# A change to a kernel

A Trainium2 kernel in raw Bass for eight cores. Each change is traced through the code before it is run; then its result is given, and at the end why.

## The inputs

From the reference program:

~~~python
D_MODEL = 1024
BATCH = 8
SEQ = 4096
DEPTH = 1
CHUNK = 64
SUB = 16
N_SUB = CHUNK // SUB
HG_DK = 128
HG_HEADS = D_MODEL // HG_DK
HG_DV = D_MODEL // HG_HEADS
HG_WIDTH = HG_HEADS * HG_DK
HG_VWIDTH = HG_HEADS * HG_DV
CONV_WIDTH = D_MODEL
CONV_TAPS = 31
FFN_HIDDEN = -(-8 * D_MODEL // (3 * 256)) * 256
DEEPNORM_ALPHA = (2 * DEPTH) ** 0.25
DEEPNORM_BETA = (8 * DEPTH) ** -0.25
LN_EPS = 1e-5
IN_WIDTH = 2 * HG_WIDTH + 2 * HG_VWIDTH + 2 * CONV_WIDTH + 2 * D_MODEL
IN_SPLITS = [HG_WIDTH,
             2 * HG_WIDTH,
             2 * HG_WIDTH + HG_VWIDTH,
             2 * HG_WIDTH + 2 * HG_VWIDTH,
             2 * HG_WIDTH + 2 * HG_VWIDTH + CONV_WIDTH,
             2 * HG_WIDTH + 2 * HG_VWIDTH + 2 * CONV_WIDTH,
             2 * HG_WIDTH + 2 * HG_VWIDTH + 2 * CONV_WIDTH + D_MODEL]
kernel_name = "hgrn2_conformer_conv_gated_hybrid"
def setup_inputs(seed: int = 0) -> dict:
    key = jax.random.key(seed)
    ks = jax.random.split(key, 20)
    f32 = jnp.float32
    def nrm(k, shape, scale):
        return jax.random.normal(k, shape, f32) * scale
    return {
        "x": jax.random.normal(ks[0], (BATCH, SEQ, D_MODEL), f32),
        "w_in": nrm(ks[1], (DEPTH, D_MODEL, IN_WIDTH), D_MODEL ** -0.5),
        "lb_param": nrm(ks[2], (DEPTH + 1, HG_WIDTH), 0.1),
        "hg_norm_g": 1.0 + nrm(ks[3], (DEPTH, HG_DV), 0.01),
        "w_hg_out": nrm(ks[4], (DEPTH, HG_VWIDTH, D_MODEL), HG_VWIDTH ** -0.5),
        "conv_w": nrm(ks[5], (DEPTH, CONV_TAPS, CONV_WIDTH), CONV_TAPS ** -0.5),
        "conv_b": nrm(ks[6], (DEPTH, CONV_WIDTH), 0.01),
        "conv_ln_g": 1.0 + nrm(ks[7], (DEPTH, CONV_WIDTH), 0.01),
        "conv_ln_b": nrm(ks[8], (DEPTH, CONV_WIDTH), 0.01),
        "w_conv_out": nrm(ks[9], (DEPTH, CONV_WIDTH, D_MODEL), CONV_WIDTH ** -0.5),
        "w_out": nrm(ks[10], (DEPTH, D_MODEL, D_MODEL), D_MODEL ** -0.5 * DEEPNORM_BETA),
        "ln1_g": 1.0 + nrm(ks[11], (DEPTH, D_MODEL), 0.01),
        "ln1_b": nrm(ks[12], (DEPTH, D_MODEL), 0.01),
        "w_ffn_in": nrm(ks[13], (DEPTH, D_MODEL, 2 * FFN_HIDDEN), D_MODEL ** -0.5),
        "w_ffn_out": nrm(ks[14], (DEPTH, FFN_HIDDEN, D_MODEL), FFN_HIDDEN ** -0.5 * DEEPNORM_BETA),
        "ln2_g": 1.0 + nrm(ks[15], (DEPTH, D_MODEL), 0.01),
        "ln2_b": nrm(ks[16], (DEPTH, D_MODEL), 0.01),
    }
~~~

## The kernel

This version passes the check below. Parts that the changes do not touch are left out, as marked.

~~~python
import numpy as np
from contextlib import ExitStack
import concourse.bass as bass
import concourse.mybir as mybir
from concourse.bass_utils import run_bass_kernel_spmd
F32 = mybir.dt.float32
BF16 = mybir.dt.bfloat16
AF = mybir.ActivationFunctionType
ALU = mybir.AluOpType
D = 1024
NH = 8
FFN = 2816
NJJ = FFN // 128
TAPS = 31
IN_W = 8192
ALPHA = 2.0 ** 0.25
LN_EPS = 1e-5
RMS_EPS = LN_EPS * 128.0
N_CORES = 8
SEQ = 4096
TS = 512
NST = SEQ // TS
GRAN = 256
ACT_SETS = {AF.Tanh: "A", AF.Silu: "A", AF.Ln: "B", AF.Exp: "B", AF.Sigmoid: "C"}
XLAT = 0.40
ACT_PEN = 2.6
ACT_HOLD = 0.0
DMA_RATE = 220000.0
class Prog:
    ENGS = ("pe", "act", "dve", "pool", "sp")
    SAME_SYNC = ("act", "dve", "pool")
    def __init__(self):
        self.ops = []
        self.lastw = {}
        self.readers = {}
        self.dsem_count = {}
        self.dsem_last = {}
        self.epoch = 0
    def add(self, eng, fn, reads=(), writes=(), dsem=None, dur=0.3, lat=0.0, tbl=None, nbytes=0, after=()):
        i = len(self.ops)
        deps = set(after)
        for r in reads:
            w = self.lastw.get(r)
            if w is not None:
                deps.add(w)
        for w_ in writes:
            lw = self.lastw.get(w_)
            if lw is not None:
                deps.add(lw)
            deps.update(self.readers.get(w_, ()))
        for r in reads:
            self.readers.setdefault(r, []).append(i)
        for w_ in writes:
            self.lastw[w_] = i
            self.readers[w_] = []
        deps.discard(i)
        op = dict(eng=eng, fn=fn, deps=deps, dsem=dsem, sig=False, dval=None, ep=self.epoch,
                  dur=dur, lat=lat, tbl=tbl, nbytes=nbytes)
        if dsem is not None:
            if dsem in self.dsem_last:
                deps.add(self.dsem_last[dsem])
            self.dsem_last[dsem] = i
            self.dsem_count[dsem] = self.dsem_count.get(dsem, 0) + 16
            op["dval"] = self.dsem_count[dsem]
        self.ops.append(op)
        return i
    def list_schedule(self):
        ops = self.ops
        n = len(ops)
        body = [i for i in range(n) if ops[i]["fn"] is not None]
        tailops = [i for i in range(n) if ops[i]["fn"] is None]
        succ = [[] for _ in range(n)]
        indeg = [0] * n
        for i in body:
            for d in ops[i]["deps"]:
                succ[d].append(i)
                indeg[i] += 1
        blev = [0.0] * n
        for i in reversed(body):
            m = 0.0
            for j in succ[i]:
                if blev[j] > m:
                    m = blev[j]
            op = ops[i]
            blev[i] = m + op["dur"] + op["lat"] + op["nbytes"] / DMA_RATE
        ready_t = [0.0] * n
        finish = [0.0] * n
        eng_free = {e: 0.0 for e in self.ENGS}
        dma_free = 0.0
        cur_tbl = None
        ready = {e: [] for e in self.ENGS}
        for i in body:
            if indeg[i] == 0:
                ready[ops[i]["eng"]].append(i)
        order = []
        left = len(body)
        while left:
            best = None
            for e in self.ENGS:
                lst = ready[e]
                if not lst:
                    continue
                if e == "act":
                    t_e = max(eng_free[e], min([ready_t[i] + (
                        ACT_HOLD if ops[i]["tbl"] not in (None, cur_tbl) else 0.0) for i in lst]))
                else:
                    t_e = max(eng_free[e], min([ready_t[i] for i in lst]))
                if best is None or t_e < best[0]:
                    best = (t_e, e)
            t_e, e = best
            lst = ready[e]
            cands = [i for i in lst if ready_t[i] <= t_e + 1e-9]
            if e == "act":
                now = [i for i in cands if ops[i]["tbl"] in (None, cur_tbl)]
                cands = now or cands
                i = max(cands, key=lambda q: (blev[q] - (ACT_PEN if (ops[q]["tbl"] not in (None, cur_tbl)) else 0.0), -q))
            else:
                i = max(cands, key=lambda q: (blev[q], -q))
            lst.remove(i)
            op = ops[i]
            dur = op["dur"]
            if e == "act" and op["tbl"] is not None and op["tbl"] != cur_tbl:
                dur += 1.3
                cur_tbl = op["tbl"]
            eng_free[e] = t_e + dur
            if op["dsem"] is not None:
                dma_free = max(dma_free, t_e + dur) + op["nbytes"] / DMA_RATE
                finish[i] = dma_free + op["lat"]
            else:
                finish[i] = t_e + dur + op["lat"]
            order.append(i)
            left -= 1
            for j in succ[i]:
                indeg[j] -= 1
                lat = 0.0 if ops[j]["eng"] == e and op["dsem"] is None else XLAT
                if finish[i] + lat > ready_t[j]:
                    ready_t[j] = finish[i] + lat
                if indeg[j] == 0:
                    ready[ops[j]["eng"]].append(j)
        order += tailops
        remap = {old: new for new, old in enumerate(order)}
        newops = [ops[i] for i in order]
        for op in newops:
            op["deps"] = {remap[d] for d in op["deps"]}
        self.ops = newops
        self.est_makespan = max(finish) if finish else 0.0
    def finalize(self):
        ops = self.ops
        for op in ops:
            keep = set()
            latest = {}
            for d in op["deps"]:
                dop = ops[d]
                if dop["dsem"] is not None:
                    keep.add(d)
                elif dop["eng"] != op["eng"] or op["eng"] in self.SAME_SYNC:
                    if d > latest.get(dop["eng"], -1):
                        latest[dop["eng"]] = d
            for d in latest.values():
                ops[d]["sig"] = True
                keep.add(d)
            op["deps"] = keep
        cnt = {}
        for op in ops:
            if op["dsem"] is None and op["sig"]:
                k = (op["eng"], op["ep"])
                cnt[k] = cnt.get(k, 0) + 1
                op["sval"] = cnt[k]
        self.max_sval = max(cnt.values()) if cnt else 0
        waited = {e: {} for e in self.ENGS}
        for op in ops:
            need = {}
            for d in op["deps"]:
                dop = ops[d]
                if dop["dsem"] is not None:
# ... lines 176 to 182 left out
            for key, val in need.items():
                if val > w.get(key, 0):
                    w[key] = val
                    waits.append((key, val))
            op["waits"] = waits
    def emit(self, block, esems, dsems):
        handles = {"pe": block.tensor, "act": block.scalar, "dve": block.vector,
                   "pool": block.gpsimd, "sp": block.sync}
        for ename in self.ENGS:
# ... lines 192 to 194 left out
            def body(eng, myops=myops, ename=ename):
                for op in myops:
                    for (kind, k), val in op["waits"]:
                        eng.wait_ge(dsems[k] if kind == "d" else esems[k], val)
                    if op["fn"] is None:
                        continue
                    inst = op["fn"](eng)
                    if op["dsem"] is not None:
                        inst.then_inc(dsems[op["dsem"]], 16)
                    elif op["sig"]:
                        inst.then_inc(esems[(ename, op["ep"])], 1)
            handles[ename](body)
class V:
    def __init__(self, ap, k):
        self.ap = ap
        self.k = k
    def r(self, pat, **kw):
        return V(self.ap.rearrange(pat, **kw), self.k)
    def bc(self, axis, shape):
        return V(self.ap.unsqueeze(axis).broadcast_to(shape), self.k)
class Tl:
    def __init__(self, nc, name, base, off, shape, dt):
        assert off % GRAN == 0
        self.esz = 4 if dt == F32 else 2
        n = 1
        for s in shape:
            n *= s
        self.bytes = n * self.esz
        self.off = off
        self.h = nc.alloc_sbuf_tensor_at("sb_" + name, [128] + list(shape), dt, offset=base + off)
        self.idx = np.arange(n).reshape(shape)
        self.cache = {}
    def __getitem__(self, sl):
        if not isinstance(sl, tuple):
            sl = (sl,)
        tag = str(sl)
        if tag not in self.cache:
            e = (self.off + self.idx[sl].ravel() * self.esz) // GRAN
            self.cache[tag] = [("m", int(g)) for g in np.unique(e)]
        return V(self.h[(slice(None),) + sl], self.cache[tag])
    def all(self):
        return self[tuple(slice(None) for _ in self.idx.shape)]
def fsz(ap):
    n = 1
    for d in ap.shape[1:]:
        n *= d
    return n
NPP = 64
NCST = 128 + 4 + TS
def build_nc():
    nc = bass.Bass("TRN2", target_bir_lowering=False)
    def din(name, shape):
        return nc.dram_tensor(name, shape, F32, kind="ExternalInput").ap()
    x_d = din("x", [SEQ, D])
    xt_d = din("xt", [NST, 128, 8 * TS])
    w1_d = din("w1", [NH, 6, 128, 1024])
    tp_d = din("tp", [8, 4, 128, 2048])
    wm_d = din("wm", [8, 128, 4 * 1024])
    wo_d = din("w_out", [D, D])
    f1_d = din("wf1", [NJJ, 128, 2048])
    f2_d = din("w_ffn_out", [FFN, D])
    pp_d = din("pp", [128, NPP])
    lnp_d = din("lnp", [128, 4, D])
    cst_d = din("cst", [128, NCST])
    out_d = nc.dram_tensor("out", [SEQ, D], F32, kind="ExternalOutput").ap()
    yD = nc.dram_tensor("yD", [8, 128, SEQ], F32, kind="Internal").ap()
    onD = nc.dram_tensor("onD", [128, NH, SEQ], BF16, kind="Internal").ap()
    mxD = nc.dram_tensor("mxD", [NST, 128, 8, TS], BF16, kind="Internal").ap()
    f1D = nc.dram_tensor("f1D", [NJJ, 128, 2048], BF16, kind="Internal").ap()
    P = Prog()
    es = ExitStack()
    with es:
        base = (nc.sbuf_base + 255) // 256 * 256
        room = nc.sbuf_usable_end - base
        K = 1024
        def tile(name, off, shape, dt):
            t = Tl(nc, name, base, int(off), shape, dt)
            assert t.off + t.bytes <= room, (name, t.off + t.bytes, room)
            return t
        class Bump:
            def __init__(self, at, end):
                self.at, self.end = int(at), int(end)
            def __call__(self, name, shape, dt):
                t = tile(name, self.at, shape, dt)
                self.at += (t.bytes + GRAN - 1) // GRAN * GRAN
                assert self.at <= self.end, (name, self.at, self.end)
                return t
        top = room // GRAN * GRAN
        c = Bump(0, 7 * K)
        identB = c("identB", [128], BF16)
        ones128 = c("ones128", [128], BF16)
        ones1024 = c("ones1024", [128], BF16)
        cst = c("cst", [NCST], F32)
        pp = c("pp", [NPP], F32)
        lbt = c("lbt", [4, NH], F32)
        st6 = [c(f"st{i}", [12], F32) for i in range(2)]
        mvs = [c(f"mv{i}", [2], F32) for i in range(2)]
        lgs = [c(f"lg{i}", [1], F32) for i in range(2)]
        rss = [c(f"rs{i}", [1], F32) for i in range(2)]
        mask = cst[0:128]
        e_rms = cst[128:129]
        e_ln = cst[129:130]
        e_ln4 = cst[130:131]
        scanmask = cst[132:132 + TS]
        xT = tile("xT", 7 * K, [NST, 8, TS], BF16)
        b = Bump(71 * K, top)
        NW = 10
        Wr = [b(f"W{i}", [8, 128], BF16) for i in range(NW)]
        Tp = [b(f"Tp{i}", [8, 2, 128], BF16) for i in range(4)]
        U2 = b("U2", [129, 32], BF16)
        Y2 = b("Y2", [32, 128], F32)
        YT = [b(f"YT{i}", [1024], F32) for i in range(4)]
        conv_end = b.at
        F = [[b(f"F{i}_{p}", [TS], F32) for i in range(4)] for p in range(2)]
# ... lines 309 to 324 left out
        NY = 11
# ... lines 326 to 332 left out
        un = [b2(f"un{i}", [8, TS], BF16) for i in range(2)]
        on = b2("on", [8, TS], BF16)
        wj = [tile(f"wj{i}", 71 * K + i * 8 * K, [4, 8, 128], BF16) for i in range(2)]
        b2 = Bump(conv_end, top)
        wj += [b2(f"wj{i}", [4, 8, 128], BF16) for i in range(2, 8)]
        mix = [b2(f"mix{i}", [TS], BF16) for i in range(4)]
        sab = [[b2(f"sab{i}_{q}", [TS], F32) for q in range(2)] for i in range(2)]
        wout = tile("wout", 7 * K, [8, D], BF16)
        wf2 = tile("wf2", 23 * K, [NJJ, D], BF16)
        lnt = tile("lnt", 71 * K, [4, D], F32)
        R = [tile(f"R{i}", Tp[0].off + i * 4 * K, [D], F32) for i in range(4)]
        mxi = [tile(f"mxi{i}", Tp[0].off + 16 * K + i * 8 * K, [8, TS], BF16) for i in range(2)]
        NF = 6
        f1r = [tile(f"f1r{i}", Tp[0].off + 32 * K + i * 4 * K, [2, 8, 128], BF16) for i in range(NF)]
        b3 = Bump(conv_end, top)
        actb = b3("actb", [NJJ, TS], BF16)
        hT = [b3(f"hT{i}", [8, TS], BF16) for i in range(2)]
        R += [b3(f"R{i}", [D], F32) for i in range(4, 8)]
        hb = [b3(f"hb{i}", [D], BF16) for i in range(2)]
        sg3 = [tile(f"sg{i}", 67 * K + i * 2 * K, [TS], F32) for i in range(2)]
        sg3 += [tile(f"sg{i}", 83 * K + i * 2 * K, [TS], F32) for i in range(2, 4)]
        psb = [es.enter_context(nc.psum_tensor(f"psb{i}", [128, 512], F32)) for i in range(8)]
        NEP = 8
        esems = {(e, ep): es.enter_context(nc.semaphore(f"s_{e}_{ep}"))
                 for e in ("pe", "act", "dve", "pool") for ep in range(NEP)}
        block = es.enter_context(nc.Block())
        def ks(*vs):
            out = []
            for v in vs:
                out += v.k
            return out
        def mm(out, lhsT, rhs, start, stop):
            o, l, r = out.ap, lhsT.ap, rhs.ap
            return P.add("pe", lambda e: e.matmul(o, lhsT=l, rhs=r, start=start, stop=stop), ks(lhsT, rhs), out.k,
                         dur=max(60, fsz(r)) / 2400.0 + 0.003, lat=0.15)
        def tr(out, in_):
            o, i, d = out.ap, in_.ap, identB.all().ap
            P.add("pe", lambda e: e.transpose(o, i, d), ks(in_, identB.all()), out.k, dur=0.06, lat=0.15)
        def act(out, in_, func, scale=None, bias=None):
            kw = {}
            rd = list(in_.k)
            ptr = 0
            for nm, v in (("scale", scale), ("bias", bias)):
                if v is None:
                    continue
                if isinstance(v, V):
                    kw[nm] = v.ap
                    rd += v.k
                    ptr += 1
                else:
                    kw[nm] = v
            o, i = out.ap, in_.ap
            return P.add("act", lambda e: e.activation(out=o, in_=i, func=func, **kw), rd, out.k,
                         dur=0.19 + fsz(o) / 1200.0 + 0.09 * ptr, tbl=ACT_SETS.get(func))
        def edur(eng, n, rate):
            return 0.16 + n / 960.0 / rate if eng == "dve" else 0.2 + n * 2.2 / 1200.0
        def tt(out, a, b_, op, eng="dve", rate=1.0):
            o, x, y = out.ap, a.ap, b_.ap
            return P.add(eng, lambda e: e.tensor_tensor(out=o, in0=x, in1=y, op=op), ks(a, b_), out.k,
                         dur=edur(eng, fsz(o), rate))
        def ts(out, a, s1, s2, op0, op1, eng="dve", rate=1.4):
            rd = list(a.k)
            sc = []
            for s in (s1, s2):
                if isinstance(s, V):
                    rd += s.k
                    sc.append(s.ap)
                else:
                    sc.append(s)
            o, x = out.ap, a.ap
            return P.add(eng, lambda e: e.tensor_scalar(out=o, in0=x, scalar1=sc[0], scalar2=sc[1], op0=op0, op1=op1),
                         rd, out.k, dur=(edur(eng, fsz(o), rate) if eng == "dve" else 0.2 + fsz(o) * 1.2 / 1200.0))
        def stt(out, a, s, b_, op0, op1, after=()):
            rd = ks(a, b_)
            if isinstance(s, V):
                rd += s.k
                sv = s.ap
            else:
                sv = s
            o, x, y = out.ap, a.ap, b_.ap
            return P.add("dve", lambda e: e.scalar_tensor_tensor(out=o, in0=x, scalar=sv, in1=y, op0=op0, op1=op1),
                         rd, out.k, dur=0.19 + fsz(o) / 960.0, after=after)
        def cp(out, in_, eng="dve", rate=1.0):
            if eng == "act":
                return act(out, in_, AF.Copy)
            o, i = out.ap, in_.ap
            return P.add(eng, lambda e: e.tensor_copy(out=o, in_=i), in_.k, out.k,
                         dur=(edur(eng, fsz(o), rate) if eng == "dve" else 0.2 + fsz(o) * 1.2 / 1200.0))
        def memset(out, val, eng="dve"):
            o = out.ap
            return P.add(eng, lambda e: e.memset(o, val), [], out.k, dur=0.1 + fsz(o) / 960.0)
        def vtr(out, in_):
            o, i = out.ap, in_.ap
            return P.add("dve", lambda e: e.transpose(out=o, in_=i), in_.k, out.k, dur=0.16 + fsz(o) / 960.0)
        dnames = []
        def dma(eng, out, in_, reads, writes, dsem, nbytes, after=()):
            if dsem not in dnames:
                dnames.append(dsem)
            return P.add(eng, lambda e: e.dma_start(out=out, in_=in_), reads, writes, dsem=dsem,
                         dur=(0.9 if eng == "pool" else 0.08), lat=2.0, nbytes=nbytes, after=after)
        def load(t, src, dsem, nbytes, cast=False, reads=(), after=()):
            return dma("pool" if cast else "sp", t.ap, src, list(reads), t.k, dsem, nbytes, after)
        ps_free = list(range(8))
        def newps():
            assert ps_free, "out of PSUM banks"
            i = ps_free.pop(0)
            return i
        def relps(*ids):
            for i in ids:
                assert i not in ps_free
                ps_free.append(i)
        def pv(i, a=0, z=512):
            return V(psb[i][:, a:z], [("ps", i)])
        def pv3(i, n):
            return V(psb[i][:].rearrange("p (a b) -> p a b", a=n), [("ps", i)])
        ctr = {}
        def ring(lst, name):
            i = ctr.get(name, 0)
            ctr[name] = i + 1
            return lst[i % len(lst)], i % len(lst)
        load(cst.all(), cst_d, "c0", 128 * NCST * 4)
        load(pp.all(), pp_d, "c1", 128 * NPP * 4)
        def wload(h, q):
            t, i = ring(Wr, "W")
            load(t.all(), w1_d[h, q].rearrange("p (k n) -> p k n", k=8), f"w{i}", 128 * 4096, cast=True)
            return t
        Wh = {}
        def xload(t, pieces):
            n = 8 // pieces
            for i in range(pieces):
                src = xt_d[t].rearrange("p (k n) -> p k n", k=8)[:, i * n:(i + 1) * n, :]
                load(xT[t, i * n:(i + 1) * n, :], src, f"x{t}_{i}", 128 * n * TS * 4, cast=True)
        Wh[("h", 0)] = [wload(0, 0)]
        xload(0, 4)
        Wh[("h", 0)] += [wload(0, q) for q in (1, 2, 3)]
        Wh[("g", 0)] = [wload(0, q) for q in (4, 5)]
        for t in range(1, NST):
            xload(t, 1)
        one = sgl[0]
        memset(one[0:128], 1.0 / 128.0)
        cp(ones128.all(), one[0:128])
        memset(one[128:256], 1.0 / 1024.0)
        cp(ones1024.all(), one[128:256])
        idf = sgl[1]
        memset(idf.all(), 0.0)
        memset(U2[0, :], 0.0)
        memset(Tb[0][0, :], 0.0)
        from_cst = V(cst.h[:, 0:128], cst[0:128].k)
        up = one[256:384]
        cp(up, from_cst)
        tt(idf[1:128], V(cst.h[:, 1:128], mask.k), V(cst.h[:, 0:127], mask.k), ALU.subtract)
        cp(idf[0:1], V(cst.h[:, 0:1], mask.k))
        cp(identB.all(), idf[0:128])
        lb0, lb1 = pp[0:8], pp[8:16]
        gn = pp[16:17]
        tt(lbt[3, :], lb0, lb1, ALU.subtract)
        act(lbt[0, :], lbt[3, :], AF.Sigmoid)
        ts(lbt[1, :], lbt[0, :], -0.5, 0.5, ALU.mult, ALU.add)
        ts(lbt[2, :], lbt[0, :], 0.5, -0.5, ALU.mult, ALU.add)
        ts(lbt[3, :], lbt[0, :], 0.5, 0.5, ALU.mult, ALU.add)
        def cbv(j):
            return pp[24 + j:25 + j]
        def cgv(j):
            return pp[32 + j:33 + j]
        def cbbv(j):
            return pp[40 + j:41 + j]
        last_pe = [0]
        def front(s):
            h, t = divmod(s, 8)
            p = s % 2
            if t == 0 and ("h", h) not in Wh:
                Wh[("h", h)] = [wload(h, q) for q in range(4)]
            wq, wf, wo, wi = Wh[("h", h)]
            F0, F1, F2, F3 = F[p]
            for (w, dst, fn) in ((wf, F1, AF.Tanh), (wq, F0, AF.Silu), (wo, og[p], AF.Silu)):
# ... lines 508 to 629 left out
        def conv(j):
# ... lines 631 to 641 left out
            for q4 in range(4):
# ... lines 643 to 646 left out
                yield
        def merged(gens):
            gens = list(gens)
            while gens:
                for g in list(gens):
                    try:
                        next(g)
                    except StopIteration:
                        gens.remove(g)
                        continue
                    yield
        def run(gens):
            for _ in merged(gens):
                pass
        def chain(*gens):
            for g in gens:
                yield from g
        def cast_f1(i, after):
            dma("pool", f1D[i], f1_d[i], [], [("f1D", i)], f"cf{i % 4}", 128 * 12288, after=[after])
        def lnconv(t):
# ... lines 667 to 694 left out
        def wmload(j):
            load(wj[j].all(), wm_d[j].rearrange("p (s k n) -> p s k n", s=4, k=8), f"wm{j}", 128 * 16384, cast=True)
        def onload(t):
            load(on.all(), onD[:, :, t * TS:(t + 1) * TS], "onl", 128 * 8192, reads=[("onD", t, h) for h in range(8)])
        def merge_tile(t):
# ... lines 700 to 719 left out
        P.epoch = 0
# ... lines 721 to 724 left out
        for s in range(64):
# ... lines 726 to 731 left out
            while gk < want:
                gg.append(glu(gk))
                gk += 1
                if gk % 8 == 0:
                    gg.append(conv(gk // 8 - 1))
            if gg:
                gens.append(chain(*gg))
            if s == 57:
                gens.append(lnconv(0))
            if s >= 8 and s % 2 == 0 and ncast < NJJ:
                cast_f1(ncast, last_pe[0])
                ncast += 1
            run(gens)
            if s == 62:
                wmload(0)
                wmload(1)
        while ncast < NJJ:
            cast_f1(ncast, last_pe[0])
            ncast += 1
        onload(0)
        for j in range(2, 8):
            wmload(j)
        for t in range(NST):
            P.epoch = 4 if t < 4 else 5
            gens = [merge_tile(t)]
            if t + 1 < NST:
                gens.append(lnconv(t + 1))
            if t == 2:
                load(wout.all(), wo_d.rearrange("(k p) n -> p k n", p=128), "wo", 128 * 32768, cast=True)
            if t >= 3:
                a, z = 4 * t - 12, 4 * t - 8
                load(wf2[a:z, :], f2_d[a * 128:z * 128, :].rearrange("(k p) n -> p k n", p=128), f"f2_{t}",
                     128 * 4096 * (z - a), cast=True)
            run(gens)
            if t + 1 < NST:
                onload(t + 1)
        load(lnt.all(), lnp_d, "lnt", 128 * 16384)
        load(wf2[20:22, :], f2_d[20 * 128:22 * 128, :].rearrange("(k p) n -> p k n", p=128), "f2_8", 128 * 8192, cast=True)
        f1q = []
        def f1load(t, jj):
            tl, i = ring(f1r, "f1r")
            load(tl.all(), f1D[jj].rearrange("p (s k n) -> p s k n", s=2, k=8), f"f1_{i}", 128 * 4096, reads=[("f1D", jj)])
            return tl
        def rload(t):
            for tb in range(4):
                i = (t % 2) * 4 + tb
                load(R[i].all(), x_d[t * TS + tb * 128:t * TS + tb * 128 + 128, :], f"r{i}", 128 * 4096)
        def mxload(t):
            load(mxi[t % 2].all(), mxD[t], f"mi{t % 2}", 128 * 8192, reads=[("mxD", t, j) for j in range(8)])
        def lnorm(r, gi, eps, hbt=None):
            q = ctr.get("ln", 0)
            ctr["ln"] = q + 1
            q %= 2
            s6, mv, lg, rs = st6[q], mvs[q], lgs[q], rss[q]
            for hf in range(2):
                o, i = s6[hf * 6:hf * 6 + 6], r[hf * 512:hf * 512 + 512]
                P.add("dve", lambda e, o=o.ap, i=i.ap: e.bn_stats(out=o, in_=i), i.k, o.k, dur=0.68)
            P.add("dve", lambda e, o=mv.all().ap, i=s6.all().ap: e.bn_aggr(out=o, in_=i), s6.all().k, mv.all().k, dur=0.2)
            act(lg.all(), mv[1:2], AF.Ln, bias=eps)
            act(rs.all(), lg.all(), AF.Exp, scale=-0.5)
            yield
            ts(r.all(), r.all(), mv[0:1], rs.all(), ALU.subtract, ALU.mult)
            tt(r.all(), r.all(), lnt[gi, :], ALU.mult)
            tt(r.all(), r.all(), lnt[gi + 1, :], ALU.add)
            if hbt is not None:
                cp(hbt.all(), r.all(), eng="act")
            yield
        def pre(t):
            rload(t)
            mxload(t)
            yield
            for tb in range(4):
                r = R[(t % 2) * 4 + tb]
                for hf in range(2):
                    ps = newps()
                    for kc in range(8):
                        mm(pv(ps), mxi[t % 2][kc, tb * 128:tb * 128 + 128], wout[kc, hf * 512:hf * 512 + 512],
                           kc == 0, kc == 7)
                    rv = r[hf * 512:hf * 512 + 512]
                    stt(rv, rv, 2.0 * ALPHA, pv(ps), ALU.mult, ALU.add)
                    relps(ps)
                    yield
                h_, _ = ring(hb, "hb")
                yield from lnorm(r, 0, e_ln4, h_)
                ps = newps()
                psv = V(psb[ps][:].bitcast(BF16), [("ps", ps)])
                for kc in range(8):
                    tr(V(psv.ap[:, kc * 128:kc * 128 + 128], psv.k), h_[kc * 128:kc * 128 + 128])
                cp(hT[t % 2][:, tb * 128:tb * 128 + 128], V(psv.ap.rearrange("p (a b) -> p a b", a=8), psv.k),
                   eng=("act" if tb % 2 else "dve"))
                relps(ps)
                yield
        def ffn1(t):
            for jj in range(NJJ):
                w = f1load(t, jj)
                pg, pu = newps(), newps()
                for (ps, si) in ((pg, 0), (pu, 1)):
                    for kc in range(8):
                        mm(pv(ps), w[si, kc, :], hT[t % 2][kc, :], kc == 0, kc == 7)
                sg, _ = ring(sg3, "sg3")
                act(sg.all(), pv(pg), AF.Silu)
                tt(actb[jj, :], sg.all(), pv(pu), ALU.mult)
                relps(pg, pu)
                yield
        def ffn2(t):
            for tb in range(4):
                i = (t % 2) * 4 + tb
                r = R[i]
                for hf in range(2):
                    ps = newps()
                    for kc in range(NJJ):
                        mm(pv(ps), actb[kc, tb * 128:tb * 128 + 128], wf2[kc, hf * 512:hf * 512 + 512],
                           kc == 0, kc == NJJ - 1)
                        if kc % 8 == 7:
                            yield
                    rv = r[hf * 512:hf * 512 + 512]
                    stt(rv, rv, ALPHA, pv(ps), ALU.mult, ALU.add)
                    relps(ps)
                    yield
                yield from lnorm(r, 2, e_ln)
                row = t * TS + tb * 128
                dma("sp", out_d[row:row + 128, :], r.all().ap, r.all().k, [], f"o{i}", 128 * 4096)
        P.epoch = 6
        run([pre(0)])
        for t in range(NST):
            P.epoch = 6 if t < 4 else 7
            gens = [chain(ffn1(t), ffn2(t))]
            if t + 1 < NST:
                gens.append(pre(t + 1))
            run(gens)
        dsems = {d: es.enter_context(nc.semaphore("d_" + d)) for d in dnames}
        P.add("sp", None)
        fin = P.ops[-1]
        P.list_schedule()
        P.finalize()
        print("list schedule: estimated makespan %.0f us, %d ops, max count %d, %d dma semaphores" % (
            P.est_makespan, len(P.ops), P.max_sval, len(dnames)))
        fin["waits"] = [(("d", f"o{i}"), P.dsem_count[f"o{i}"]) for i in range(8)]
        P.emit(block, esems, dsems)
    return nc
def make_consts():
    cst = np.zeros((128, NCST), np.float32)
    p = np.arange(128)[:, None]
    t = np.arange(128)[None, :]
    cst[:, 0:128] = (p <= t).astype(np.float32)
    cst[:, 128] = RMS_EPS
    cst[:, 129] = LN_EPS
    cst[:, 130] = 4.0 * LN_EPS
    m = np.zeros(TS, np.float32)
    m[::64] = 1.0
    cst[:, 132:132 + TS] = m
    return cst
def pack_params(lb_param, hg_norm_g, conv_b, conv_ln_g, conv_ln_b):
    pp = np.zeros((128, NPP), np.float32)
    pp[:, 0:16] = lb_param.reshape(2, NH, 128).transpose(2, 0, 1).reshape(128, 16)
    pp[:, 16] = hg_norm_g.reshape(128)
    pp[:, 24:32] = conv_b.reshape(8, 128).T
    pp[:, 32:40] = conv_ln_g.reshape(8, 128).T
    pp[:, 40:48] = conv_ln_b.reshape(8, 128).T
    return pp
def toeplitz(conv_w):
    m = np.zeros((1024, 2, 32, 32), np.float32)
    for r in range(32):
        for q in range(32):
# ... lines 896 to 899 left out
    m = m.reshape(8, 4, 32, 2, 32, 32)
    out = np.zeros((8, 4, 32, 32, 2, 4, 32), np.float32)
    for g in range(4):
        out[:, g, :, :, :, g, :] = m[:, g].transpose(0, 3, 1, 2, 4)
    out = out.reshape(8, 128, 4, 8 * 2 * 128).transpose(0, 2, 1, 3)
    return np.ascontiguousarray(out)
def blocks(w):
    n = w.shape[1] // 128
    return np.ascontiguousarray(w.reshape(8, 128, n, 128).transpose(2, 1, 0, 3)).reshape(n, 128, 1024)
def make_in_maps(x, w_in, lb_param, hg_norm_g, w_hg_out, conv_w, conv_b, conv_ln_g, conv_ln_b,
                 w_conv_out, w_out, ln1_g, ln1_b, w_ffn_in, w_ffn_out, ln2_g, ln2_b):
    f = lambda a: np.ascontiguousarray(np.asarray(a, dtype=np.float32))
    lnp = np.ascontiguousarray(np.broadcast_to(
        np.stack([f(ln1_g)[0], f(ln1_b)[0], f(ln2_g)[0], f(ln2_b)[0]])[None], (128, 4, D)))
    wb = blocks(f(w_in)[0]).reshape(8, 8, 128, 1024)
    w1 = np.ascontiguousarray(np.stack([wb[0], wb[1], wb[3], wb[2], wb[4], wb[5]], axis=1))
    w1 = w1[:, [0, 1, 2, 3, 4, 5]]
    wm = np.stack([wb[6], wb[7], blocks(f(w_conv_out)[0]), blocks(f(w_hg_out)[0])], axis=2)
# ... lines 918 to 930 left out
        maps.append(dict(shared, x=xs[i], xt=np.ascontiguousarray(xt).reshape(NST, 128, 8 * TS)))
    return maps
def kernel(**inputs):
    in_maps = make_in_maps(**inputs)
    nc = build_nc()
    res = run_bass_kernel_spmd(nc, in_maps, core_ids=list(range(N_CORES)))
    return np.stack([np.asarray(r["out"], dtype=np.float32) for r in res.results], axis=0)
~~~

## The check

Each version is built for the chip and then run in the instruction-level simulator with its race detector on. The run must end, and the outputs must be finite and agree with the reference within bounds. A version can fail by a data race, a semaphore race, a deadlock, NaN or inf, wrong values, a read of memory that it has not written, or a refusal by the build. The simulator fills memory that was never written with NaN and refuses most reads of bytes that still belong to an earlier tile.

## Change 1, to the kernel above

~~~diff
--- before.py
+++ after.py
@@ -36,7 +36,7 @@
         self.dsem_count = {}
         self.dsem_last = {}
         self.epoch = 0
-    def add(self, eng, fn, reads=(), writes=(), dsem=None, dur=0.3, lat=0.0, tbl=None, nbytes=0, after=()):
+    def add(self, eng, fn, reads=(), writes=(), dsem=None, dur=0.3, lat=0.0, tbl=None, nbytes=0, after=(), behind=()):
         i = len(self.ops)
         deps = set(after)
         for r in reads:
@@ -54,7 +54,7 @@
             self.lastw[w_] = i
             self.readers[w_] = []
         deps.discard(i)
-        op = dict(eng=eng, fn=fn, deps=deps, dsem=dsem, sig=False, dval=None, ep=self.epoch,
+        op = dict(eng=eng, fn=fn, behind=set(behind), deps=deps, dsem=dsem, sig=False, dval=None, ep=self.epoch,
                   dur=dur, lat=lat, tbl=tbl, nbytes=nbytes)
         if dsem is not None:
             if dsem in self.dsem_last:
@@ -72,7 +72,7 @@
         succ = [[] for _ in range(n)]
         indeg = [0] * n
         for i in body:
-            for d in ops[i]["deps"]:
+            for d in ops[i]["deps"] | ops[i]["behind"]:
                 succ[d].append(i)
                 indeg[i] += 1
         blev = [0.0] * n
@@ -240,7 +240,7 @@
         n *= d
     return n
 NPP = 64
-NCST = 128 + 4 + TS
+NCST = 128 + 4
 def build_nc():
     nc = bass.Bass("TRN2", target_bir_lowering=False)
     def din(name, shape):
@@ -287,6 +287,7 @@
         cst = c("cst", [NCST], F32)
         pp = c("pp", [NPP], F32)
         lbt = c("lbt", [4, NH], F32)
+        scm = c("scm", [TS], F32)
         st6 = [c(f"st{i}", [12], F32) for i in range(2)]
         mvs = [c(f"mv{i}", [2], F32) for i in range(2)]
         lgs = [c(f"lg{i}", [1], F32) for i in range(2)]
@@ -295,7 +296,6 @@
         e_rms = cst[128:129]
         e_ln = cst[129:130]
         e_ln4 = cst[130:131]
-        scanmask = cst[132:132 + TS]
         xT = tile("xT", 7 * K, [NST, 8, TS], BF16)
         b = Bump(71 * K, top)
         NW = 10
@@ -348,9 +348,9 @@
         actb = b3("actb", [NJJ, TS], BF16)
         hT = [b3(f"hT{i}", [8, TS], BF16) for i in range(2)]
         R += [b3(f"R{i}", [D], F32) for i in range(4, 8)]
-        hb = [b3(f"hb{i}", [D], BF16) for i in range(2)]
+        hb = [tile(f"hb{i}", 87 * K + i * 2 * K, [D], BF16) for i in range(2)]
         sg3 = [tile(f"sg{i}", 67 * K + i * 2 * K, [TS], F32) for i in range(2)]
-        sg3 += [tile(f"sg{i}", 83 * K + i * 2 * K, [TS], F32) for i in range(2, 4)]
+        sg3 += [b3(f"sg{i}", [TS], F32) for i in range(2, 4)]
         psb = [es.enter_context(nc.psum_tensor(f"psb{i}", [128, 512], F32)) for i in range(8)]
         NEP = 8
         esems = {(e, ep): es.enter_context(nc.semaphore(f"s_{e}_{ep}"))
@@ -361,10 +361,10 @@
             for v in vs:
                 out += v.k
             return out
-        def mm(out, lhsT, rhs, start, stop):
+        def mm(out, lhsT, rhs, start, stop, behind=()):
             o, l, r = out.ap, lhsT.ap, rhs.ap
             return P.add("pe", lambda e: e.matmul(o, lhsT=l, rhs=r, start=start, stop=stop), ks(lhsT, rhs), out.k,
-                         dur=max(60, fsz(r)) / 2400.0 + 0.003, lat=0.15)
+                         dur=max(60, fsz(r)) / 2400.0 + 0.003, lat=0.15, behind=behind)
         def tr(out, in_):
             o, i, d = out.ap, in_.ap, identB.all().ap
             P.add("pe", lambda e: e.transpose(o, i, d), ks(in_, identB.all()), out.k, dur=0.06, lat=0.15)
@@ -425,11 +425,18 @@
             o, i = out.ap, in_.ap
             return P.add("dve", lambda e: e.transpose(out=o, in_=i), in_.k, out.k, dur=0.16 + fsz(o) / 960.0)
         dnames = []
+        row = {}
         def dma(eng, out, in_, reads, writes, dsem, nbytes, after=()):
             if dsem not in dnames:
                 dnames.append(dsem)
+            if row:
+                i = dma_add(eng, out, in_, reads, writes, dsem, nbytes, after, [row[eng]] if eng in row else [])
+                row[eng] = i
+                return i
+            return dma_add(eng, out, in_, reads, writes, dsem, nbytes, after, [])
+        def dma_add(eng, out, in_, reads, writes, dsem, nbytes, after, behind):
             return P.add(eng, lambda e: e.dma_start(out=out, in_=in_), reads, writes, dsem=dsem,
-                         dur=(0.9 if eng == "pool" else 0.08), lat=2.0, nbytes=nbytes, after=after)
+                         dur=(0.9 if eng == "pool" else 0.08), lat=2.0, nbytes=nbytes, after=after, behind=behind)
         def load(t, src, dsem, nbytes, cast=False, reads=(), after=()):
             return dma("pool" if cast else "sp", t.ap, src, list(reads), t.k, dsem, nbytes, after)
         ps_free = list(range(8))
@@ -450,8 +457,6 @@
             i = ctr.get(name, 0)
             ctr[name] = i + 1
             return lst[i % len(lst)], i % len(lst)
-        load(cst.all(), cst_d, "c0", 128 * NCST * 4)
-        load(pp.all(), pp_d, "c1", 128 * NPP * 4)
         def wload(h, q):
             t, i = ring(Wr, "W")
             load(t.all(), w1_d[h, q].rearrange("p (k n) -> p k n", k=8), f"w{i}", 128 * 4096, cast=True)
@@ -462,12 +467,25 @@
             for i in range(pieces):
                 src = xt_d[t].rearrange("p (k n) -> p k n", k=8)[:, i * n:(i + 1) * n, :]
                 load(xT[t, i * n:(i + 1) * n, :], src, f"x{t}_{i}", 128 * n * TS * 4, cast=True)
-        Wh[("h", 0)] = [wload(0, 0)]
+        row["none"] = 0
+        first = {}
+        for i, q in enumerate((1, 0, 2, 3)):
+            load(YT[i].all(), w1_d[0, q], f"yt{i}", 128 * 4096)
+            first[q], _ = ring(Wr, "W")
+            if i == 0:
+                load(pp.all(), pp_d, "c1", 128 * NPP * 4)
+        load(cst.all(), cst_d, "c0", 128 * NCST * 4)
         xload(0, 4)
-        Wh[("h", 0)] += [wload(0, q) for q in (1, 2, 3)]
-        Wh[("g", 0)] = [wload(0, q) for q in (4, 5)]
+        Wh[("h", 0)] = [first[q] for q in range(4)]
+        Wh[("g", 0)] = [wload(0, q) for q in (5, 4)][::-1]
         for t in range(1, NST):
             xload(t, 1)
+        row.clear()
+        for i, q in enumerate((1, 0, 2, 3)):
+            cp(first[q].all().r("p k n -> p (k n)"), YT[i].all(), rate=1.6)
+        memset(scm.all(), 0.0)
+        memset(V(scm.h[:, 0:TS:64], scm.all().k), 1.0)
+        scanmask = scm.all()
         one = sgl[0]
         memset(one[0:128], 1.0 / 128.0)
         cp(ones128.all(), one[0:128])
@@ -762,9 +780,10 @@
                 a, z = 4 * t - 12, 4 * t - 8
                 load(wf2[a:z, :], f2_d[a * 128:z * 128, :].rearrange("(k p) n -> p k n", p=128), f"f2_{t}",
                      128 * 4096 * (z - a), cast=True)
+            if t == NST - 1:
+                break
             run(gens)
-            if t + 1 < NST:
-                onload(t + 1)
+            onload(t + 1)
         load(lnt.all(), lnp_d, "lnt", 128 * 16384)
         load(wf2[20:22, :], f2_d[20 * 128:22 * 128, :].rearrange("(k p) n -> p k n", p=128), "f2_8", 128 * 8192, cast=True)
         f1q = []
@@ -796,6 +815,8 @@
             if hbt is not None:
                 cp(hbt.all(), r.all(), eng="act")
             yield
+        last_pre = [0]
+        last_ffn = [0]
         def pre(t):
             rload(t)
             mxload(t)
@@ -805,8 +826,9 @@
                 for hf in range(2):
                     ps = newps()
                     for kc in range(8):
-                        mm(pv(ps), mxi[t % 2][kc, tb * 128:tb * 128 + 128], wout[kc, hf * 512:hf * 512 + 512],
-                           kc == 0, kc == 7)
+                        last_pre[0] = mm(pv(ps), mxi[t % 2][kc, tb * 128:tb * 128 + 128],
+                                         wout[kc, hf * 512:hf * 512 + 512], kc == 0, kc == 7,
+                                         [last_pre[0]] if kc == 0 and last_pre[0] else [])
                     rv = r[hf * 512:hf * 512 + 512]
                     stt(rv, rv, 2.0 * ALPHA, pv(ps), ALU.mult, ALU.add)
                     relps(ps)
@@ -840,8 +862,9 @@
                 for hf in range(2):
                     ps = newps()
                     for kc in range(NJJ):
-                        mm(pv(ps), actb[kc, tb * 128:tb * 128 + 128], wf2[kc, hf * 512:hf * 512 + 512],
-                           kc == 0, kc == NJJ - 1)
+                        last_ffn[0] = mm(pv(ps), actb[kc, tb * 128:tb * 128 + 128], wf2[kc, hf * 512:hf * 512 + 512],
+                                         kc == 0, kc == NJJ - 1,
+                                         [last_ffn[0]] if kc == 0 and last_ffn[0] else [])
                         if kc % 8 == 7:
                             yield
                     rv = r[hf * 512:hf * 512 + 512]
@@ -851,8 +874,12 @@
                 yield from lnorm(r, 2, e_ln)
                 row = t * TS + tb * 128
                 dma("sp", out_d[row:row + 128, :], r.all().ap, r.all().k, [], f"o{i}", 128 * 4096)
+        def late(n, g):
+            for _ in range(n):
+                yield
+            yield from g
+        run(gens + [late(13, pre(0))])
         P.epoch = 6
-        run([pre(0)])
         for t in range(NST):
             P.epoch = 6 if t < 4 else 7
             gens = [chain(ffn1(t), ffn2(t))]
@@ -877,9 +904,6 @@
     cst[:, 128] = RMS_EPS
     cst[:, 129] = LN_EPS
     cst[:, 130] = 4.0 * LN_EPS
-    m = np.zeros(TS, np.float32)
-    m[::64] = 1.0
-    cst[:, 132:132 + TS] = m
     return cst
 def pack_params(lb_param, hg_norm_g, conv_b, conv_ln_g, conv_ln_b):
     pp = np.zeros((128, NPP), np.float32)
~~~

### Trace

1. The hunks in order.
- `Prog.add` gains `behind`, stored on the op. `list_schedule` adds those edges to `succ` and `indeg`.
- `NCST` drops from 644 to 132. `scm` ([TS] fp32) is allocated in `c`, and the old `scanmask` slice and its host fill go.
- `hb` moves to 87K and 89K; `sg3[2:4]` moves from 87K and 89K to `b3`.
- `mm` passes `behind`. `dma` chains on a dict `row` while it is non-empty.
- The start is reordered: four weight blocks go through `YT` on the sp queue, then a vector copy into `Wr`; `scm` is memset.
- The merge loop breaks at `t == NST - 1` before `run(gens)`.
- `pre` and `ffn2` order their PE groups by `last_pre` and `last_ffn`.
- `late` is added; `run(gens + [late(13, pre(0))])` replaces `run([pre(0)])`, under epoch 5.

2. `behind` edges. Every edge names an index returned by an earlier `add`, so no cycle can form. `deps | behind` is a set, so an edge present in both counts once in `succ` and once in `indeg`. `behind` is not remapped after ordering, but the printed part of `finalize` iterates `op["deps"]` only. All such edges join ops of one engine: DMA issues of one queue, or matmuls. They order issue and remove no data wait.

3. Does the name `row` collide? `ffn2` assigns `row = t * TS + tb * 128`, local to that function, while `dma` closes over the dict of `build_nc`. After `row.clear()` the dict is falsy and the plain path runs. While active, `row["none"] = 0` makes it truthy, and `row[eng]` is read only under `if eng in row`. It closes.

4. Start-up weights. For i=0..3, q=1,0,2,3, `load(YT[i].all(), w1_d[0, q], ...)` moves [128,1024] fp32 into 4 KiB. `ring(Wr, "W")` hands out slots 0..3. The copies write `first[q]` from the same YT[i], with the view `p k n -> p (k n)` matching 8×128. `[first[q] for q in range(4)]` restores order 0,1,2,3. `wload(0,5)` and `wload(0,4)` take slots 4 and 5, and `[::-1]` gives [q4, q5]. The copy reads `YT[i].k`, so it depends on the load, and later YT writers depend on the copy. The vector copy fp32 to bf16 in SBUF is an ordinary cast.

5. Constants. `c` in bytes: identB, ones128, ones1024 = 768; cst 528 → 768; pp 256; lbt 128 → 256; scm 2048; eight small tiles at 256 = 2048. The sum is 6144, below 7168. `cst[:, 128..130]` fits 132 columns. `memset(scm.all(), 0.0)` and then 1.0 at `0:TS:64` reproduce `m[::64] = 1.0`; the second memset depends on the first through the shared keys. `scanmask` is bound before the loop that calls the generators.

6. Layout. `b` starts at 71K: ten W of 2K reach 91K, so `Tp[0].off` is 91K. `hb` occupies 87K to 91K, clear of `lnt` (71K..87K) and R[0] (91K). `b3` holds actb 22K, hT 16K, R 16K and 4K of sg, replacing 4K of hb, so its total is unchanged. `wj[0]` is 71K..79K, `wj[1]` is 79K..87K. `wf2` row r lies at 23K + 2K·r; rows 20 and 21 are 63K..67K. `xT[7]` is 63K..71K.

7. Merge loop by hand. At t=0, `gens = [merge_tile(0), lnconv(1)]`, `run(gens)` executes the bodies, and `onload(1)` follows. At t=3 the load of `wf2[0:4]` covers 23K..31K, which is xT[2], already used; then merge_tile(3) runs. At t=6, `wf2[12:16]` covers 47K..55K = xT[5], then the bodies and `onload(7)`. At t=7, `gens = [merge_tile(7)]`, `wf2[16:20]` covers 55K..63K = xT[6], and then `break`. `merged` drives its members with `next(g)`, so they are iterators; if merge_tile is a plain generator, as its use suggests, none of its ops have been added yet.

8. What is added between that break and the new `run`? The two unchanged lines: `load(lnt.all(), lnp_d, "lnt", ...)`, writing 71K..87K, and `load(wf2[20:22, :], ...)`, writing 63K..67K. Only then does `run(gens + [late(13, pre(0))])` add the body of merge_tile(7). In the passing version `run(gens)` for t=7 stood before both loads. Does anything reload the overwritten weights? The printed `wmload` calls are 0 and 1 at s=62 and 2..7 before the merge loop, once each for all eight sequence tiles. Lines 700 to 719 of merge_tile are left out; but the eight `wj` buffers hold the merge weights of the eight output blocks, and mxD tile 7 needs blocks 0 and 1 like every other tile.

9. Does the tracker repair this? `add` takes program order as truth. The lnt load becomes `lastw` of the granules at 71K..87K. It waits for the tile-6 readers, and the tile-7 matmuls on `wj[0]` and `wj[1]` then depend on the lnt load. Everything is ordered, with neither race nor deadlock from it: the matmuls reliably read LayerNorm parameters as weights. Likewise xT[7, 0:4] holds ffn weights if merge_tile reads xT[7], as the w_in blocks 6 and 7 in `wm` suggest.

10. What values result? lnt holds fp32 numbers such as 1 + 0.01·n, broadcast to 128 partitions. Read as bf16, every second element is the low 16 bits of an fp32 mantissa, practically random. Eight of those bits fall on the bf16 exponent, so about 1 in 256 is all ones, that is inf or NaN. wj[0] covers 2048 such low halves, about 8 of them bad, and wj[1] as many. Other low halves carry exponents near 1e38. A stationary column with NaN, or inf times inputs of both signs, gives NaN in PSUM for every token of that column. The chance that none of about 4096 halves is inf or NaN is near e^-16.

11. Remaining place: `late(13, ...)`. pre(0) loads R[0..3] (91K..107K) and mxi[0] (107K..115K) in round 14 while merge_tile(7) may still be active. Whether it then still reads `on` or `un` there depends on the left-out allocation and yield count. `pre` holds one bank across a yield; the merge's bank use is also left out. Neither is needed for the verdict. The epoch change only moves some counts from epoch 6 to 5.

12. Weighing. The start-up and scheduler changes hold. The deferred body of merge_tile(7) comes after the loads of lnt and wf2[20:22] in the order the tracker enforces, on every schedule. Tile 7 should be computed with fp32 parameter bits as bf16 weights for blocks 0 and 1, so NaN or inf should turn up in PSUM, in mxD tile 7 and in the last 512 output rows. Merely finite wrong values is the lesser alternative.

Verdict before the run: it produces NaN or inf (chance of passing: 4 in 100).

### Result

The version read memory that it had not written, or went out of bounds.

~~~text
RuntimeError: Attempt to read data for sbuf tensor sb_wj0_142 (id: 105) accessed memory that's potentially conflicting with
  - sb_lnt_160 (line 224, 
~~~

## Trying a fix

Step 8 found it, steps 9 and 10 foresaw NaN instead: `sb_wj0_142` (id 105) is `wj[0]`, read by `merge_tile(7)`, and `sb_lnt_160` is the `lnt` loaded over it too early. The text is cut after "line 224". `wf2[20:22]` likely hits `xT[7]` alike. Both loads must follow tile 7.

~~~diff
--- before.py
+++ after.py
@@ -785,6 +785,10 @@
             run(gens)
             onload(t + 1)
-        load(lnt.all(), lnp_d, "lnt", 128 * 16384)
-        load(wf2[20:22, :], f2_d[20 * 128:22 * 128, :].rearrange("(k p) n -> p k n", p=128), "f2_8", 128 * 8192, cast=True)
+        merged_all = []
+        def tail(g):
+            yield from g
+            load(lnt.all(), lnp_d, "lnt", 128 * 16384)
+            load(wf2[20:22, :], f2_d[20 * 128:22 * 128, :].rearrange("(k p) n -> p k n", p=128), "f2_8", 128 * 8192, cast=True)
+            merged_all.append(True)
         f1q = []
         def f1load(t, jj):
@@ -878,6 +882,11 @@
             for _ in range(n):
                 yield
+            for _ in range(4):
+                next(g)
+                yield
+            while not merged_all:
+                yield
             yield from g
-        run(gens + [late(13, pre(0))])
+        run([tail(chain(*gens)), late(13, pre(0))])
         P.epoch = 6
         for t in range(NST):
~~~

`tail` records both loads after the last operation of `merge_tile(7)`. `late` lets `pre(0)` pass four yields, none of which reads `lnt`, then holds it until those loads are recorded; `hT[0]`, which shares bytes with `wj[4]` and `wj[5]`, is held too. The early loads of `R[0]` to `R[3]` and `mxi[0]` may still cover `un` or `on`, whose offsets are not printed, and the merge may hold all banks. Both seem less likely than a pass. Chance of passing: 77 in 100.

The patched version passed the check.

The pass confirms that recording the two loads after tile 7 removes the refused read; the patched version was not run on a chip. It cures the fault, but gives up recording `pre(0)` beyond four yields beside the merge. NaN belongs to steps 10 and 12, not "steps 9 and 10". "Both loads must follow tile 7" is too strong: `lnt` need follow only its reads of `wj[0]` and `wj[1]`. That `wf2[20:22]` and `xT[7]` share 63K..67K follows from the printed offsets; that `merge_tile(7)` reads `xT[7]` rests on left-out lines, and moving `wf2[20:22]` was not tested alone.

## Why change 1 failed

`Prog.add` takes the order in which operations are added as truth: a read gets the bytes of the last writer recorded before it, whichever tile was meant. That rule comes from the code, and it orders the wrong read as faithfully as the right one. Before the change `run(gens)` added tile 7's reads ahead of the reuse of their bytes. A chip would be harmed: the code's own dependency makes it multiply by LayerNorm parameters.

The trace in hindsight. The cause was right, the outcome was not: the forecast was NaN or inf, while the run stopped at a refused read of another tile's bytes. Steps 8 and 9 decided the cause. Step 12 is false in "NaN or inf should turn up in PSUM": the checker objects at the read, before any product of it exists. Step 12 also says too much in placing the whole deferred body after the loads "on every schedule": `list_schedule` holds back only the operations that share bytes with the loads, and those that depend on them. Because the checker objects at the read, step 9's "the matmuls reliably read LayerNorm parameters as weights" does not hold in the simulator. Step 10's arithmetic recounts correctly (2048 low halves, about 8 bad), but no run shows its values. Step 8 leaned on the left-out lines of merge_tile for the reads of `wj`; the message confirms `wj[0]`. Step 9's read of `xT[7]` stays likely only. Step 11 is false in "`pre` holds one bank across a yield": both `relps(ps)` calls stand before the next `yield`, and no yield falls between `newps()` and `relps(ps)`; the verdict did not use it. Step 11 also missed that `pre(0)` writes `hT[0]` over bytes of `wj[4]` and `wj[5]`; whether tile 7 would still have read them then depends on left-out lines, and the patch holds that write back. Step 11's doubt about `R` and `mxi` concerns loads that the patched version still issues after 13 yields, and it passes in the simulator.

To carry over. When a change defers running a generator past later statements, list every write recorded between the old and new place, and compare its byte range with the bytes that the deferred body reads before rewriting them. Compare it also with the bytes that the body writes, since the body can spoil what was placed there for a later reader. If such a read overlaps another tile's write under a checker that tracks tile ownership, expect in most cases a refused read before any NaN.
